# A change to a kernel

A Trainium2 kernel in raw Bass. Each change is traced through the code before it is run; then its result is given, and at the end why.

## The inputs

From the reference program:

~~~python
D_MODEL = 2048
BATCH = 1
SEQ = 256
DEPTH = 1
CHUNK = 128
A_GROUPS = 8
A_WIDTH = 1024
A_GROUP_DIM = A_WIDTH // A_GROUPS
B_HEADS = 8
B_HEAD_DIM = 128
B_WIDTH = B_HEADS * B_HEAD_DIM
Q_BLOCK = 128
N_EXPERTS = 32
TOP_K = 4
D_EXPERT = 512
SWIGLU_LIMIT = 7.0
SWIGLU_ALPHA = 1.702
DEEPNORM_ALPHA = (2.0 * DEPTH) ** 0.25
DEEPNORM_BETA = (8.0 * DEPTH) ** -0.25
LN_EPS = 1e-5
NEG_INF = -1e30
IN_SPLITS = (A_WIDTH, 2 * A_WIDTH, 2 * A_WIDTH + B_WIDTH, 2 * A_WIDTH + 2 * B_WIDTH,
             2 * A_WIDTH + 3 * B_WIDTH, 2 * A_WIDTH + 3 * B_WIDTH + B_HEADS,
             2 * A_WIDTH + 3 * B_WIDTH + B_HEADS + D_MODEL)
IN_COLS = 2 * A_WIDTH + 3 * B_WIDTH + B_HEADS + 2 * D_MODEL
kernel_name = "hybrid_sgu_fox_moe_deepnorm_adaln"
_drawn_inputs = setup_inputs
def setup_inputs(seed: int = 0) -> dict:
    key = jax.random.key(seed)
    ks = jax.random.split(key, 24)
    L, D, E, F = DEPTH, D_MODEL, N_EXPERTS, D_EXPERT
    def nrm(k, shape, scale):
        return jax.random.normal(k, shape, jnp.float32) * scale
    tril = jnp.tril(jnp.ones((CHUNK, CHUNK), jnp.float32))
    return {
        "x": nrm(ks[0], (BATCH, SEQ, D), 1.0),
        "c": nrm(ks[1], (BATCH, D), 1.0),
        "w_ada": nrm(ks[2], (L, D, 6 * D), 0.1 * D ** -0.5),
        "b_ada": nrm(ks[3], (L, 6 * D), 0.02),
        "w_in": nrm(ks[4], (L, D, IN_COLS), D ** -0.5),
        "b_f": 2.0 + nrm(ks[5], (L, B_HEADS), 0.5),
        "sgu_ln_g": 1.0 + nrm(ks[6], (L, A_GROUPS, A_GROUP_DIM), 0.02),
        "spatial_w": tril * nrm(ks[7], (L, A_GROUPS, CHUNK, CHUNK), CHUNK ** -0.5),
        "spatial_b": 1.0 + nrm(ks[8], (L, A_GROUPS, CHUNK), 0.02),
        "w_proj_a": nrm(ks[9], (L, A_WIDTH, D), A_WIDTH ** -0.5),
        "w_proj_b": nrm(ks[10], (L, B_WIDTH, D), B_WIDTH ** -0.5),
        "w_o": nrm(ks[11], (L, D, D), DEEPNORM_BETA * D ** -0.5),
        "ln1_g": 1.0 + nrm(ks[12], (L, D), 0.02),
        "ln1_b": nrm(ks[13], (L, D), 0.02),
        "router_w": nrm(ks[14], (L, D, E), D ** -0.5),
        "router_b": nrm(ks[15], (L, E), 0.01),
        "w_gate": nrm(ks[16], (L, E, D, F), D ** -0.5),
        "b_gate": nrm(ks[17], (L, E, F), 0.02),
        "w_up": nrm(ks[18], (L, E, D, F), D ** -0.5),
        "b_up": nrm(ks[19], (L, E, F), 0.02),
        "w_down": nrm(ks[20], (L, E, F, D), DEEPNORM_BETA * F ** -0.5),
        "b_down": nrm(ks[21], (L, E, D), 0.02),
        "ln2_g": 1.0 + nrm(ks[22], (L, D), 0.02),
        "ln2_b": nrm(ks[23], (L, D), 0.02),
    }
def setup_inputs(seed=0):
    import zlib
    import numpy as np
    out = dict(_drawn_inputs(seed))
    spreads = {}
    factors = {'sgu_ln_g': 5.105,
     'spatial_b': 7.315,
     'router_b': 2.717,
     'b_gate': 8.0,
     'b_up': 8.0,
     'b_down': 6.401,
     'ln2_g': 2.831,
     'ln2_b': 2.879}
    for name, (base, spread) in spreads.items():
        noise = np.random.default_rng([zlib.crc32(name.encode()), seed]).standard_normal(out[name].shape)
        drawn = base * np.exp(spread * noise) if base else spread * noise
        out[name] = __import__('jax').numpy.asarray(drawn.astype(out[name].dtype))
    for name, factor in factors.items():
        out[name] = (out[name] * factor).astype(out[name].dtype)
    return out
~~~

## The kernel

This version passes the check below. Parts that the changes do not touch are left out, as marked.

~~~python
from contextlib import ExitStack
import concourse.bass as bass
from concourse import mybir
F32 = mybir.dt.float32
F32R = mybir.dt.float32r
I32 = mybir.dt.int32
U32 = mybir.dt.uint32
ALU = mybir.AluOpType
ACT = mybir.ActivationFunctionType
AX = mybir.AxisListType
P = 128
D = 2048
SEQ = 256
TB = SEQ // P
KD = D // P
AW = 1024
HEADS = 8
E = 32
# ... lines 19 to 27 left out
COLS = 512
# ... lines 29 to 32 left out
GA = 10
GG = 8
F_COL = GA * COLS
RAW_SLOTS = 6
EXP_SLOTS = 8
# ... lines 38 to 41 left out
KPU = 4
PAIRS = E // 2
KB = 1024
U_, V_, Q_, K_, VB_ = 0, AW, 2 * AW, 3 * AW, 4 * AW
NADA1 = 2 * KD
NPROJ = D // COLS
def layer(nc, A, mod_dram, x1_dram, out):
    ctx = ExitStack()
    with ctx:
        def sem(name):
            return ctx.enter_context(nc.semaphore(name))
# ... lines 53 to 56 left out
        def place(name, shape, dt=F32, at=None):
            size = 4
            for n in shape[1:]:
                size *= n
            size = (size + 31) // 32 * 32
            if at is None:
                at = cursor[0]
                cursor[0] += size
            assert at + size <= room, (name, at + size, room)
            return nc.alloc_sbuf_tensor_at(name, shape, dt, offset=base + at)
        raw = [place(f"raw{s}", [P, KPU, COLS]) for s in range(RAW_SLOTS)]
        x = place("x", [P, TB, D])
# ... lines 69 to 92 left out
        hT = place("hT", [P, KD, SEQ])
        zA = place("zA", [P, TB, F_COL])
        zG = place("zG", [P, TB, GG * COLS])
        acc = place("acc", [P, 4, D])
        tmp = place("tmp", [P, 2, 1536])
        condT = place("condT", [P, KD])
        bada2 = place("bada2", [64, P])
        modrow = place("modrow", [64, P])
# ... lines 101 to 112 left out
        o_hT = phase
        o_zA = o_hT + 16 * KB
        o_zG = o_zA + 40 * KB
        o_acc = o_zG + 32 * KB
        o_tmp = o_acc + 32 * KB
        o_end = o_tmp + 12 * KB
        acc1 = place("acc1", [P, 2, D], at=o_zG)
        mask3 = place("mask3", [P, 3, P])
        cumT = place("cumT", [HEADS, SEQ])
        probs = tmp[:, 1, :].rearrange("p (h c) -> p h c", h=4)
        probsT = tmp[:, 0, :].rearrange("p (h c) -> p h c", h=4)
        wsT = tmp[:, 0, 0:HEADS * P].rearrange("p (g t) -> p g t", g=HEADS)
        lng = tmp[:, 1, 0:AW]
        ws_raw = place("ws_raw", [P, HEADS, P], at=o_acc)
        c_rows = place("c_rows", [KD, P], at=o_acc + 4 * KB)
        bada_rows = place("bada_rows", [2 * KD, P], at=o_acc + 5 * KB)
# ... lines 129 to 134 stand in the diff
        h2T = place("h2T", [P, KD, SEQ], at=o_zG + 16 * KB)
        rw = place("rw", [P, KD, E], at=o_tmp)
        bdown = place("bdown", [E, D], at=o_hT + 112 * KB)
        logit = place("logit", [P, TB, E], at=o_tmp + 2 * KB)
        mask = place("mask", [P, TB, E], at=o_tmp + 2 * KB + 256)
# ... lines 140 to 145 left out
        combT = place("combT", [E, SEQ], at=o_hT + 136 * KB)
        N96 = OVER * E
        o_over = o_hT + 16 * KB
        pc96 = place("pc96", [P, 2 * TB, N96], at=o_over)
        mask96 = place("mask96", [P, TB, N96], at=o_over + 2 * KB)
        pc96T = place("pc96T", [N96, 2 * SEQ], at=o_over + 3 * KB)
# ... lines 152 to 156 left out
        out_acc = place("out_acc", [P, TB, D], at=o_hT + 16 * KB)
        hi = [place(f"hi{s}", [P, KPU, COLS], F32R, at=o_hT + (32 + 8 * s) * KB) for s in range(HI_SLOTS)]
        lo = [place(f"lo{s}", [P, KPU, COLS], F32R, at=o_hT + o * KB) for s, o in enumerate((0, 8, 64, 72))]
        raw += [place(f"raw{6 + s}", [P, KPU, COLS], at=o_hT + o * KB) for s, o in enumerate((104, 80))]
        y = place("y", [P, D], at=o_hT + 112 * KB)
        hsel = place("hsel", [P, KD, P], F32R, at=o_hT + 120 * KB)
        gu_sb = place("gu_sb", [P, 2, FE], at=o_hT + 128 * KB)
        gate_up_T = gu_sb[:, 0, :]
        act = place("act", [P, FC * SLOTS], at=o_hT + 132 * KB)
        sel = place("sel", [P, TB, P], at=o_hT + 133 * KB)
        selw = place("selw", [P, TB, P], at=o_hT + 134 * KB)
        selwT = place("selwT", [P, SEQ], at=o_hT + 135 * KB)
        pair = place("pair", [P, KD, P], at=RAW_SLOTS * 8 * KB)
        x1_back = place("x1_back", [P, D], at=o_hT + 56 * KB)
        g2_row, ln2g, ln2b = [place(f"row_{n}", [P, D], at=o_hT + (32 + 8 * i) * KB) for i, n in enumerate(["g2", "ln2g", "ln2b"])]
        bank = ctx.enter_context(nc.psum_tensor("bank", [P, 8, COLS], F32))
# ... lines 173 to 175 left out
        landed = [sem(f"landed{s}") for s in range(EXP_SLOTS)]
# ... lines 177 to 196 left out
        ada2_done = sem("ada2_done")
# ... lines 198 to 200 left out
        main_used = sem("main_used")
# ... lines 202 to 217 left out
        scores_done = sem("scores_done")
        max_done = sem("max_done")
        exp_done = sem("exp_done")
        probs_done = sem("probs_done")
        pT_done = sem("pT_done")
# ... lines 223 to 228 stand in the diff
        cols2_copied = sem("cols2_copied")
        modT_done = sem("modT_done")
        modrow_done = sem("modrow_done")
        mod_stored = sem("mod_stored")
        merged_done = sem("merged_done")
        mT_done = sem("mT_done")
        mT_copied = sem("mT_copied")
        row_in = {n: sem(f"in_{n}") for n in ("g1", "ln1g", "ln1b", "sc2", "sh2", "rw", "rb", "bdown", "g2", "ln2g", "ln2b")}
# ... lines 237 to 296 left out
        def win_unit(g, u, gates=False):
            col = g * COLS + (HEADS if gates else 0)
            return A["w_in"][0, u * COLS:(u + 1) * COLS, bass.ds(col, COLS)].rearrange("(k p) f -> p k f", p=P)
        def square_unit(w, n, u):
            return w[0, u * COLS:(u + 1) * COLS, n * COLS:(n + 1) * COLS].rearrange("(k p) f -> p k f", p=P)
        def gu_unit(e, i):
            w = A["w_gate"] if i % 2 == 0 else A["w_up"]
            r = (i // 2) * KPU * P
            return w[0, e, r:r + KPU * P, :].rearrange("(k p) f -> p k f", p=P)
        def down_unit(e, c):
            return A["w_down"][0, e, c * P:(c + 1) * P, :].rearrange("p (n f) -> p n f", n=KPU)
        def flat(slot):
            return slot[:, :, :].rearrange("p k f -> p (k f)")
        MAIN_FILLS = NADA1 // RAW_SLOTS
        ADA_FILLS = NADA1 // RAW_SLOTS + 1
# ... lines 312 to 319 left out
        EXP_FILLS = [ADA_FILLS + 2 * KD] * 2 + [MAIN_FILLS + GA + GG + 2 * NPROJ] * 4 + [0] * 2
        GM = GA + GG
        block = ctx.enter_context(nc.Block())
        @block.sync
        def _(sp):
            def ada1_load(i, m):
                sp.dma_start(flat(raw[m]), ada_unit(3 * i + m // 2, m % 2)).then_inc(landed[m], 16)
            for m in range(RAW_SLOTS):
                ada1_load(0, m)
            with sp.Fori(1, NADA1 // RAW_SLOTS) as i:
                for m in range(RAW_SLOTS):
                    sp.wait_ge(ada1_done, i * RAW_SLOTS + m - 5)
                    ada1_load(i, m)
            for m in range(2):
                sp.wait_ge(ada1_done, NADA1 - 2 + m - 5)
                ada1_load(NADA1 // RAW_SLOTS, m)
            def mixer_loads(g, gates, ada):
                first = isinstance(g, int) and g == 0
                for u in range(4):
                    if first:
                        sp.wait_ge(ada1_done, NADA1 - RAW_SLOTS + u + 1)
                    else:
                        sp.wait_ge(main_used, 4 * g + u - 3)
                    sp.dma_start(raw[2 + u][:, :, :], win_unit(g, u, gates)).then_inc(landed[2 + u], 16)
                    if ada:
                        j = u
                        if first and j < 2:
                            sp.wait_ge(ada1_done, NADA1 - 1 + j)
                        else:
                            sp.wait_ge(ada2_done, 4 * g + j - 1)
                        sp.dma_start(flat(raw[j % 2]), ada_unit(g, 2 + j)).then_inc(landed[j % 2], 16)
            mixer_loads(0, False, True)
            with sp.Fori(1, GA) as g:
                mixer_loads(g, False, True)
            for g in range(GA, GM):
                mixer_loads(g, True, g < KD)
            for n in range(NPROJ):
                for u in range(4):
                    sp.wait_ge(main_used, 4 * (GM + n) + u - 3)
                    w = A["w_proj_a"] if u < 2 else A["w_proj_b"]
                    sp.dma_start(raw[2 + u][:, :, :], square_unit(w, n, u % 2)).then_inc(landed[2 + u], 16)
            for n in range(NPROJ):
                for u in range(4):
                    sp.wait_ge(main_used, 4 * (GM + NPROJ + n) + u - 3)
# ... lines 364 to 375 stand in the diff
            for i in range(GU // 2):
                sp.wait_ge(lo_ready, i + 1)
                task_load(i, gu_unit(1, i))
            def expert_of(X):
                return sp.value_load(task_i[0:1, bass.ds(X, 1)], min_val=0, max_val=E - 1)
            def await_slot(X, j):
                if j in DOWN_BEHIND:
                    sp.wait_ge(down_used, X * FC + (DOWN_BEHIND[j] + 1))
                else:
                    sp.wait_ge(lo_ready, X * GU + LO_BEHIND[j])
            def turn_loads(X, m, plan):
                experts = {k: expert_of(X + k) for k in sorted({k for k, _ in plan.values()})}
                for j, (k, i) in plan.items():
                    await_slot(X, j)
                    if (k == -1 and i == 0) or (k == 1 and i < 2):
                        sp.sem_inc(loads_begun, 1)
                    task_load((TURN * (m + 1) + j) % EXP_SLOTS, down_unit(experts[k], i) if k == -1 else gu_unit(experts[k], i))
            sp.wait_ge(tables_done, 1)
            turns = sp.value_load(turns_i[0:1, 0:1], min_val=PAIRS - 1, max_val=PAIRS - 1 + EXTRA // 2)
            with sp.Fori(0, turns) as q:
# ... lines 396 to 400 left out
            for c, j in enumerate(TAIL_DOWN):
                await_slot(last, j)
                if c == 0:
                    sp.sem_inc(loads_begun, 1)
                task_load((TURN + j) % EXP_SLOTS, down_unit(e, c))
            sp.wait_ge(unit_used, last * GU + GU)
            for name, dst, src in [("g2", g2_row, mod_dram[3 * KD:4 * KD, :].rearrange("k c -> (k c)")),
                                   ("ln2g", ln2g, A["ln2_g"][0, :]), ("ln2b", ln2b, A["ln2_b"][0, :])]:
                sp.dma_start(dst[:, :], src.partition_broadcast(P)).then_inc(row_in[name], 16)
            sp.wait_ge(x1_stored, 16)
            sp.dma_start(x1_back[:, :], x1_dram[:, :]).then_inc(x1_loaded, 16)
            for tb in range(TB):
                sp.wait_ge(out_ready, tb + 1)
                sp.dma_start(out[0, tb * P:(tb + 1) * P, :], out_acc[:, tb, :]).then_inc(out_stored, 16)
            sp.wait_ge(out_stored, 16 * TB)
        @block.gpsimd
        def _(pool):
            steps = [0]
            def chain(ins):
                steps[0] += 1
                ins.then_inc(pool_step, 1)
                pool.wait_ge(pool_step, steps[0])
# ... lines 423 to 440 left out
            for b in range(OVER):
                rows = slice(b * E, (b + 1) * E)
# ... lines 443 to 454 left out
            pool.wait_ge(modrow_done, 1)
            pool.dma_start(mod_dram[:, :], modrow[:, :]).then_inc(mod_stored, 16)
            pool.wait_ge(mod_stored, 16)
            pool.wait_ge(main_used, 4 * (GM + NPROJ))
            for name, dst, src in [("g1", g1_row, mod_dram[0:KD, :].rearrange("k c -> (k c)")),
# ... lines 460 to 463 left out
                if name == "ln1b":
                    pool.wait_ge(mT_done, 2 * NPROJ)
                pool.dma_start(dst[:, :], src.partition_broadcast(P)).then_inc(row_in[name], 16)
            pool.dma_start(rw[:, :, :], A["router_w"][0].rearrange("(k p) e -> p k e", p=P)).then_inc(row_in["rw"], 16)
            pool.dma_start(rb_row[:, :], A["router_b"][0:1, :]).then_inc(row_in["rb"], 16)
            pool.dma_start(bdown[:, :], A["b_down"][0]).then_inc(row_in["bdown"], 16)
# ... lines 470 to 473 left out
            for n in range(4):
                pool.memset(y[:, n * COLS:(n + 1) * COLS], 0.0).then_inc(y_filled, 1)
        @block.tensor
        def _(pe):
# ... lines 478 to 507 left out
            def main_unit(G, u):
                pe.wait_ge(landed[2 + u], (G + MAIN_FILLS + 1) * 16)
            def group(G, lhsT, banks):
                for u in range(4):
                    main_unit(G, u)
                    if isinstance(G, int) and G == 0:
                        pe.wait_ge(h_done, 4 * (u + 1))
                    for tb in range(TB):
                        for kk in range(KPU):
                            last = pe.matmul(bank[:, banks[tb], :], lhsT[:, u * KPU + kk, tb * P:(tb + 1) * P],
                                             raw[2 + u][:, kk, :], start=(u == 0 and kk == 0),
                                             stop=(u == 3 and kk == KPU - 1))
                    last.then_inc(main_used, 1)
            def win_group(G, parity):
                if not (isinstance(G, int) and G < 2):
                    pe.wait_ge(z_copied, G * 2 - 2)
                group(G, hT, [2 * parity, 2 * parity + 1])
# ... lines 525 to 531 left out
            for tb in range(TB):
                for k in range(KD):
                    pe.matmul(bank[:, 4, tb * HEADS:(tb + 1) * HEADS], hT[:, k, tb * P:(tb + 1) * P], wf[:, k, :],
# ... lines 535 to 537 left out
            def qkT(half):
                for h in range(4 * half, 4 * half + 4):
# ... lines 540 to 546 left out
                    for i, off in enumerate((Q_, Q_, K_, K_)):
                        last = T(bank[:, b, i * P:(i + 1) * P], zA[:, i % 2, off + h * P:off + (h + 1) * P])
                    last.then_inc(qkT_done, 1)
            def sgu():
# ... lines 551 to 553 left out
                for g in range(HEADS):
                    pe.matmul(bank[:, 4 + g // 2, (g % 2) * SEQ:(g % 2 + 1) * SEQ], wsT[:, g, :],
                              zA[:, 0:TB, V_ + g * P:V_ + (g + 1) * P], start=True, stop=True).then_inc(sgu_done, 1)
            def cumulate():
# ... lines 558 to 561 left out
                pe.matmul(bank[:, 4, HEADS:2 * HEADS], ones[:, :], l0, start=True, stop=False)
                pe.matmul(bank[:, 4, HEADS:2 * HEADS], tri_incl[:, :], l1, start=False, stop=True)
                pe.matmul(bank[0:HEADS, 5, 0:P], l0, tri_incl[:, :], start=True, stop=True)
                pe.matmul(bank[0:HEADS, 5, P:SEQ], l0, ones[:, :], start=True, stop=False)
                pe.matmul(bank[0:HEADS, 5, P:SEQ], l1, tri_incl[:, :], start=False, stop=True).then_inc(cum_done, 1)
            def scores(half):
# ... lines 568 to 573 stand in the diff
                        o = bank[:, 4 + hh, tb * P:tb * P + (tb + 1) * P]
                        pe.matmul(o, zA[:, tb, Q_ + h * P:Q_ + (h + 1) * P], zA[:, 0:tb + 1, K_ + h * P:K_ + (h + 1) * P],
                                  start=True, stop=False)
                        last = pe.matmul(o, ident[0:HEADS, h:h + 1].to_broadcast([HEADS, P]), cumT[:, 0:(tb + 1) * P],
                                         start=False, stop=True)
                    last.then_inc(scores_done, 1)
            def probsT_of(half):
                for hh in range(4):
                    pe.wait_ge(probs_done, 4 * half + hh + 1)
# ... lines 583 to 585 left out
            def oT(half):
                for hh in range(4):
                    h = 4 * half + hh
                    pe.wait_ge(pT_copied, h + 1)
                    pe.matmul(bank[:, 4 + hh, 0:SEQ], zA[:, 0, VB_ + h * P:VB_ + (h + 1) * P], probsT[:, hh, 0:SEQ],
                              start=True, stop=False)
                    pe.matmul(bank[:, 4 + hh, P:SEQ], zA[:, 1, VB_ + h * P:VB_ + (h + 1) * P], probsT[:, hh, SEQ:3 * P],
                              start=False, stop=True).then_inc(oT_done, 1)
            def yaT():
                pe.wait_ge(z_copied, 2 * GM)
                for b in range(4):
                    for i in range(4):
                        tb, c = i // 2, 2 * b + i % 2
                        last = T(bank[:, b, i * P:(i + 1) * P], zA[:, tb, U_ + c * P:U_ + (c + 1) * P])
                    last.then_inc(yaT_done, 1)
            after = {10: [lambda: qkT(0)], 11: [lambda: qkT(1)], 12: [sgu], 13: [cumulate], 14: [lambda: scores(0)],
                     15: [lambda: probsT_of(0)], 16: [lambda: oT(0), lambda: scores(1)],
                     17: [lambda: probsT_of(1), yaT, lambda: oT(1)]}
            for G in range(GA, GM):
                win_group(G, G % 2)
# ... lines 606 to 633 stand in the diff
                pe.wait_ge(merged_done, 2 * (n + 1))
                for b in range(2):
                    for i in range(4):
                        k, tb = 2 * b + i // 2, i % 2
                        last = T(bank[:, s + b, i * P:(i + 1) * P], zG[:, tb, n * COLS + k * P:n * COLS + (k + 1) * P])
                    last.then_inc(mT_done, 1)
            for n in range(NPROJ):
                project(n)
                if n == 0:
                    pe.wait_ge(cols2_copied, 1)
                    T(bank[0:4 * KD, 6, 0:P], modcol[:, :]).then_inc(modT_done, 1)
                if n:
                    mergedT(n - 1)
            mergedT(NPROJ - 1)
# ... lines 648 to 656 stand in the diff
                for b in range(4):
                    for i in range(4):
                        k = 4 * b + i
                        last = T(bank[:, 4 * tb + b, i * P:(i + 1) * P], h2[:, tb, k * P:(k + 1) * P])
                    last.then_inc(h2T_done, 1)
            for tb in range(TB):
                pe.wait_ge(h2T_copied, 4 * (tb + 1))
                if tb == 0:
                    pe.wait_ge(row_in["rw"], 16)
                    pe.wait_ge(row_in["rb"], 16)
# ... lines 667 to 689 left out
            def gather(g, pieces):
                for b in pieces:
# ... lines 692 to 695 left out
                    for c in range(4 * b, 4 * b + 4):
                        for tb in range(TB):
                            last = pe.matmul(bank[:, 6 + b % 2, (c % 4) * P:(c % 4 + 1) * P], h2[:, tb, c * P:(c + 1) * P],
# ... lines 699 to 708 left out
            def gate_and_up(X, i):
# ... lines 710 to 714 left out
                for kk in range(KPU):
                    for part in (hi[i % HI_SLOTS], lo[i % LO_SLOTS]):
                        last = pe.matmul(bank[:, i % 2, :], hsel[:, (i // 2) * KPU + kk, :], part[:, kk, :],
                                         start=(i < 2 and kk == 0 and part is hi[i % HI_SLOTS]),
                                         stop=(i >= GU - 2 and kk == KPU - 1 and part is lo[i % LO_SLOTS]))
# ... lines 720 to 726 left out
            def scatter(q, pieces):
                for i in pieces:
# ... lines 729 to 731 left out
                    pe.matmul(bank[:, 7 if i % 2 == 0 else 6, :], selwT[:, tb * P:(tb + 1) * P],
                              y[:, n * COLS:(n + 1) * COLS], start=True, stop=True).then_inc(scattered, 1)
# ... lines 734 to 738 left out
            def down(X, q, off, c):
# ... lines 740 to 743 left out
                pe.wait_ge(landed[s], (q * 3 + (off // EXP_SLOTS + EXP_FILLS[s] + 1)) * 16)
# ... lines 745 to 790 left out
            pe.wait_ge(row_in["bdown"], 16)
            for i in range(GU):
# ... lines 793 to 796 left out
                pe.matmul(bank[:, 4 + i % 2, :], combT[:, tb * P:(tb + 1) * P],
                          bdown[:, n * COLS:(n + 1) * COLS], start=True, stop=True).then_inc(bias_done, 1)
# ... lines 799 to 819 left out
        def _(act_):
            def copy(dst, src, **k):
                return act_.activation(dst, src, ACT.Copy, **k)
            act_.dma_start(c_rows[:, :], A["c"][0, :].rearrange("(k p) -> k p", p=P)).then_inc(c_loaded, 16)
            for dst, src in ((bada_rows[:, :], A["b_ada"][0, 0:2 * D].rearrange("(k p) -> k p", p=P)),
# ... lines 825 to 829 left out
                             (bada2[:, :], A["b_ada"][0, 2 * D:6 * D].rearrange("(k p) -> k p", p=P))):
# ... lines 831 to 833 left out
            act_.dma_start(wf[:, :, :], A["w_in"][0, :, F_COL:F_COL + HEADS].rearrange("(k p) f -> p k f", p=P)).then_inc(wf_loaded, 16)
            act_.wait_ge(cT_done, 1)
            copy(cT[:, 0, :], bank[:, 0, 0:KD]).then_inc(sig_c, 1)
            act_.activation(cT[:, 1, :], bank[:, 0, 0:KD], ACT.Sigmoid).then_inc(sig_c, 1)
            act_.wait_ge(rowsT_done, 1)
            copy(wsT[:, 0:4, :], bank[:, 2, :]).then_inc(rowsT_copied, 1)
            copy(wsT[:, 4:8, :], bank[:, 3, :]).then_inc(rowsT_copied, 1)
            copy(badaT[:, :], bank[:, 1, 0:2 * KD])
            copy(bsT[:, :], bank[:, 1, 32:32 + HEADS])
            copy(bgu[:, :, 0:FC], bank[:, 1, P:2 * P].rearrange("p (e c) -> p e c", e=E))
            copy(bgu[:, :, FC:2 * FC], bank[:, 1, 2 * P:3 * P].rearrange("p (e c) -> p e c", e=E)).then_inc(rowsT_copied, 1)
            for b in range(8):
                act_.wait_ge(xT_done, b + 1)
                copy(hT[:, 2 * b:2 * b + 2, :], bank[:, (4 + b) % 8, :]).then_inc(xT_copied, 1)
            def z_out(G, parity, dst, func):
                act_.wait_ge(main_used, G * 4 + 4)
                for tb in range(TB):
                    act_.activation(dst(tb), bank[:, 2 * parity + tb, :], func).then_inc(z_copied, 1)
            def zA_cols(G):
                return lambda tb: zA[:, tb, bass.ds(G * COLS, COLS)]
            with act_.Fori(0, 2) as i:
                for parity in range(2):
                    G = i * 2 + parity
# ... lines 857 to 861 left out
            with act_.Fori(3, 5) as i:
                for parity in range(2):
                    G = i * 2 + parity
# ... lines 865 to 871 left out
            def gate_out(G):
                z_out(G, G % 2, lambda tb: zG[:, tb, (G - GA) * COLS:(G - GA + 1) * COLS], ACT.Sigmoid)
            def qkT_out(half):
                for h in range(4 * half, 4 * half + 4):
                    act_.wait_ge(qkT_done, h + 1)
                    copy(zA[:, 0:TB, Q_ + h * P:Q_ + (h + 1) * P], bank[:, 4 + h % 4, 0:SEQ].rearrange("p (t c) -> p t c", t=TB),
                         scale=SCALE).then_inc(qkT_copied, 1)
                    copy(zA[:, 0:TB, K_ + h * P:K_ + (h + 1) * P], bank[:, 4 + h % 4, SEQ:2 * SEQ].rearrange("p (t c) -> p t c", t=TB)
                         ).then_inc(qkT_copied, 1)
            def cum_out():
                act_.wait_ge(cum_done, 1)
                copy(cum[:, :], bank[:, 4, 0:2 * HEADS]).then_inc(cum_copied, 1)
                copy(cumT[:, :], bank[0:HEADS, 5, 0:SEQ], scale=-1.0).then_inc(cum_copied, 1)
            def exps(half):
                act_.wait_ge(max_done, half + 1)
# ... lines 887 to 890 left out
                                    accum_out=sums[:, 2 * hh + 1:2 * hh + 2]).then_inc(exp_done, 1)
            def pT_out(half):
                for hh in range(4):
                    act_.wait_ge(pT_done, 4 * half + hh + 1)
                    copy(probsT[:, hh, :], bank[:, 4 + hh, 0:3 * P]).then_inc(pT_copied, 1)
# ... lines 896 to 908 stand in the diff
            qkT_out(1)
            gate_out(12)
            gate_out(13)
            cum_out()
            gate_out(14)
# ... lines 914 to 917 left out
            oT_out(0)
            exps(1)
            gate_out(17)
            pT_out(1)
            yaT_out()
# ... lines 923 to 932 stand in the diff
            for tb in range(TB):
                for b in range(4):
                    act_.wait_ge(h2T_done, 4 * tb + b + 1)
                    copy(h2T[:, 4 * b:4 * b + 4, tb * P:(tb + 1) * P],
                         bank[:, 4 * tb + b, :].rearrange("p (k c) -> p k c", k=4)).then_inc(h2T_copied, 1)
            def hi_part(X, i, off, q=0):
                s = off % EXP_SLOTS
                act_.wait_ge(landed[s], (q * 3 + (off // EXP_SLOTS + EXP_FILLS[s] + 1)) * 16)
                if not (isinstance(X, int) and X == 0 and i < HI_SLOTS):
                    act_.wait_ge(unit_used, X * GU + (i + 1 - HI_SLOTS))
                copy(hi[i % HI_SLOTS][:, :, :], raw[s][:, :, :]).then_inc(hi_ready, 1)
# ... lines 944 to 951 left out
            copy(combT[:, :], bank[0:E, 2, 0:SEQ]).then_inc(combT_copied, 1)
            def pair_out(g, pieces=range(4)):
                for b in pieces:
                    act_.wait_ge(gathered, g * 4 + (b + 1))
                    copy(pair[:, 4 * b:4 * b + 4, :], bank[:, 6 + b % 2, :]).then_inc(pair_copied, 1)
            def tokens_hi(g, half):
                act_.wait_ge(pair_copied, g * 4 + 4)
                for b in range(2):
                    copy(hsel[:, 8 * b:8 * b + 8, 0:SLOTS], pair[:, 8 * b:8 * b + 8, half * SLOTS:(half + 1) * SLOTS]
                         ).then_inc(hsel_hi, 1)
            def rows_of(X, i):
                act_.wait_ge(unit_used, X * GU + (GU - 1 + i))
                copy(gu_sb[:, i, :], bank[:, i, :]).then_inc(gu_copied, 1)
# ... lines 965 to 967 left out
            def weights_out(q):
                act_.wait_ge(selwT_done, q + 1)
                copy(selwT[:, :], bank[:, 7, 0:SEQ]).then_inc(selwT_filled, 1)
            def rows_down(X, half):
                act_.wait_ge(down_used, X * FC + FC)
                for n in range(4):
                    copy(y[half * SLOTS:(half + 1) * SLOTS, n * COLS:(n + 1) * COLS],
# ... lines 975 to 1033 left out
        def _(dve):
            steps = [0]
            def chain(ins):
                steps[0] += 1
                ins.then_inc(dve_step, 1)
                dve.wait_ge(dve_step, steps[0])
# ... lines 1040 to 1042 left out
            def add_unit(dst, slot, k, done):
                return dve.scalar_tensor_tensor(out=dst, in0=flat(slot), scalar=condT[:, k], in1=dst,
                                                op0=ALU.mult, op1=ALU.add).then_inc(done, 1)
            def ada1(i, m):
# ... lines 1047 to 1049 left out
                dve.wait_ge(landed[m], (i + 1) * 16)
# ... lines 1051 to 1060 left out
            dve.tensor_tensor(mod1[:, 0:KD], bank[:, 0, 0:KD], badaT[:, 0:KD], ALU.add).then_inc(mod1_done, 1)
            dve.scalar_tensor_tensor(out=mod1[:, KD:2 * KD], in0=bank[:, 0, KD:2 * KD], scalar=1.0, in1=badaT[:, KD:2 * KD],
                                     op0=ALU.add, op1=ALU.add).then_inc(mod1_done, 1)
            dve.wait_ge(mod1_done, 2)
            dve.wait_ge(xT_copied, 8)
            for k in range(KD):
                dve.tensor_scalar(hT[:, k, :], hT[:, k, :], mod1[:, KD + k:KD + k + 1], mod1[:, k:k + 1],
                                  ALU.mult, ALU.add).then_inc(h_done, 1)
            def ada2(k):
                for j in range(4):
                    if not (isinstance(k, int) and k == 0):
                        dve.wait_ge(ada2_done, k * 4 + j - 3)
                    dve.wait_ge(landed[j % 2], (k * 2 + j // 2 + ADA_FILLS + 1) * 16)
# ... lines 1074 to 1079 left out
            for tb in range(TB):
                for g in range(HEADS):
                    dve.bn_stats(st[:, tb * HEADS + g, :], zA[:, tb, V_ + g * P:V_ + (g + 1) * P]).then_inc(v_stat, 1)
# ... lines 1083 to 1086 left out
            dve.tensor_scalar(mv[:, :, 1], mv[:, :, 1], EPS, None, ALU.add).then_inc(v_var, 1)
# ... lines 1088 to 1091 left out
            for tb in range(TB):
                for g in range(HEADS):
                    v = zA[:, tb, V_ + g * P:V_ + (g + 1) * P]
                    i = tb * HEADS + g
                    ins = dve.tensor_scalar(v, v, mv[:, i, 0:1], rstd[:, i:i + 1], ALU.subtract, ALU.mult)
                ins.then_inc(vn_done, 1)
            for tb in range(TB):
# ... lines 1099 to 1101 left out
                v = zA[:, tb, V_:V_ + AW]
# ... lines 1103 to 1107 left out
            dve.tensor_tensor(lf[:, :], lf[:, :], lt[:, :], ALU.subtract).then_inc(lf_done, 2)
            def gate_u():
                for g in range(HEADS):
                    dve.wait_ge(sgu_done, g + 1 if g % 2 else g + 2)
                    u = zA[:, 0:TB, U_ + g * P:U_ + (g + 1) * P]
                    dve.scalar_tensor_tensor(out=u, in0=bank[:, 4 + g // 2, (g % 2) * SEQ:(g % 2 + 1) * SEQ].rearrange("p (t c) -> p t c", t=TB),
                                             scalar=bsT[:, g:g + 1], in1=u, op0=ALU.add, op1=ALU.mult).then_inc(ya_done, 1)
            def maxima(half):
                if half:
                    dve.wait_ge(pT_done, 4)
                for hh in range(4):
                    h = 4 * half + hh
                    dve.wait_ge(scores_done, h + 1)
                    dve.scalar_tensor_tensor(out=probs[:, hh, 0:P], in0=bank[:, 4 + hh, 0:P], scalar=cum[:, h:h + 1],
                                             in1=mask3[:, 0, :], op0=ALU.add, op1=ALU.add).then_inc(scored, 1)
                    dve.scalar_tensor_tensor(out=probs[:, hh, P:3 * P], in0=bank[:, 4 + hh, P:3 * P], scalar=cum[:, HEADS + h:HEADS + h + 1],
                                             in1=mask3[:, 1:3, :].rearrange("p b c -> p (b c)"), op0=ALU.add, op1=ALU.add).then_inc(scored, 1)
                for hh in range(4):
                    dve.wait_ge(scored, 8 * half + 2 * hh + 2)
                    dve.tensor_reduce(mx[:, 0, 2 * hh:2 * hh + 1], probs[:, hh, 0:P], AX.X, ALU.max).then_inc(scored_max, 1)
                    dve.tensor_reduce(mx[:, 0, 2 * hh + 1:2 * hh + 2], probs[:, hh, P:3 * P], AX.X, ALU.max).then_inc(scored_max, 1)
                dve.wait_ge(scored_max, 8 * half + 8)
                dve.tensor_scalar(mx[:, 1, :], mx[:, 0, :], -1.0, None, ALU.mult).then_inc(max_done, 1)
            def normalise(half):
                dve.wait_ge(exp_done, 8 * (half + 1))
# ... lines 1133 to 1138 left out
            ada2(11)
            ada2(12)
            gate_u()
            ada2(13)
            ada2(14)
            dve.wait_ge(cum_copied, 2)
# ... lines 1145 to 1155 stand in the diff
                    gb = zG[:, tb, D + n * COLS:D + (n + 1) * COLS]
                    dve.tensor_tensor(ga, bank[:, 4 * (n % 2) + tb, :], ga, ALU.mult).then_inc(gated, 1)
                    dve.tensor_tensor(gb, bank[:, 4 * (n % 2) + 2 + tb, :], gb, ALU.mult).then_inc(gated, 1)
                for tb in range(TB):
                    ga = zG[:, tb, n * COLS:(n + 1) * COLS]
# ... lines 1161 to 1169 stand in the diff
                    chain(dve.scalar_tensor_tensor(out=t, in0=g1_row[:, cols], scalar=1.0, in1=bank[:, 2 * (n % 2) + tb, :],
                                                   op0=ALU.add, op1=ALU.mult))
                    dve.scalar_tensor_tensor(out=x[:, tb, cols], in0=x[:, tb, cols], scalar=ALPHA, in1=t,
                                             op0=ALU.mult, op1=ALU.add).then_inc(res_done, 1)
# ... lines 1174 to 1183 stand in the diff
                    for tb in range(TB):
                        dve.wait_ge(res_done, 2 * n + tb + 1)
                        chain(dve.bn_stats(st[:, 4 * tb + n, :], x[:, tb, cols]))
            def norm_stats(t, tb, var, pieces=range(4)):
                for i in pieces:
                    ins = dve.bn_stats(st[:, 4 * tb + i, :], t[:, tb, i * COLS:(i + 1) * COLS])
                chain(ins)
                chain(dve.bn_aggr(mv[:, tb, :], st[:, 4 * tb:4 * tb + 4, :].rearrange("p a b -> p (a b)")))
                dve.tensor_scalar(mv[:, tb, 1:2], mv[:, tb, 1:2], EPS, None, ALU.add).then_inc(var, 1)
            def normalise_rows(t, tb, std):
# ... lines 1194 to 1196 left out
                chain(dve.tensor_scalar(row, row, mv[:, tb, 0:1], rstd[:, tb:tb + 1], ALU.subtract, ALU.mult))
            def gain_and_shift(dst, row, gain, shift):
                chain(dve.tensor_tensor(dst, row, gain[:, :], ALU.mult))
                return dve.tensor_tensor(dst, dst, shift[:, :], ALU.add)
            dve.wait_ge(res_done, 2 * NPROJ)
            for tb in range(TB):
                norm_stats(x, tb, var1, [NPROJ - 1])
            for tb in range(TB):
                normalise_rows(x, tb, std1)
                gain_and_shift(h2[:, tb, :], x[:, tb, :], sc2_row, sh2_row).then_inc(h2_done, 1)
            for tb in range(TB):
# ... lines 1208 to 1216 left out
                for i in range(TOPK):
# ... lines 1218 to 1221 left out
                    else:
                        chain(dve.tensor_scalar(onehot[:, :], *hot, None, ALU.is_equal))
                        chain(dve.tensor_tensor(mask[:, tb, :], mask[:, tb, :], onehot[:, :], ALU.add))
                        chain(dve.scalar_tensor_tensor(out=comb[:, tb, 0:E], in0=onehot[:, :], scalar=topw[:, tb, i:i + 1],
                                                       in1=comb[:, tb, 0:E], op0=ALU.mult, op1=ALU.add))
# ... lines 1227 to 1234 left out
            def lo_part(X, i, off):
                dve.wait_ge(hi_ready, X * GU + (i + 1))
                dve.tensor_tensor(lo[i % LO_SLOTS][:, :, :], raw[off % EXP_SLOTS][:, :, :], hi[i % HI_SLOTS][:, :, :].bitcast(F32),
                                  ALU.subtract).then_inc(lo_ready, 1)
# ... lines 1239 to 1268 left out
            gain_and_shift(x[:, 0, :], x[:, 0, :], ln1g, ln1b).then_inc(x1_done, 1)
            lo_part(0, 1, 1)
            lo_part(0, 2, 2)
            gain_and_shift(x[:, 1, :], x[:, 1, :], ln1g, ln1b).then_inc(x1_done, 1)
# ... lines 1273 to 1284 left out
            def tokens_lo(X, half):
                for b in range(2):
                    dve.wait_ge(hsel_hi, X * 2 + (b + 1))
                    dve.tensor_tensor(hsel[:, 8 * b:8 * b + 8, SLOTS:P], pair[:, 8 * b:8 * b + 8, half * SLOTS:(half + 1) * SLOTS],
                                      hsel[:, 8 * b:8 * b + 8, 0:SLOTS].bitcast(F32), ALU.subtract).then_inc(hsel_lo, 1)
            def add_back(q, pieces=range(8)):
                for i in pieces:
# ... lines 1292 to 1294 left out
                    dve.tensor_tensor(o, o, bank[:, 7 if i % 2 == 0 else 6, :], ALU.add).then_inc(scatter_added, 1)
            def activate(X, e):
# ... lines 1297 to 1299 left out
                dve.tensor_tensor(gate_up_T.rearrange("p (c s) -> p c s", s=SLOTS),
                                  bank[:, 6, :].rearrange("p (c s) -> p c s", s=SLOTS), bias, ALU.add).then_inc(biased, 1)
# ... lines 1302 to 1306 left out
                dve.scalar_tensor_tensor(out=u, in0=u, scalar=1.0, in1=g, op0=ALU.add, op1=ALU.mult).then_inc(gate_up, 1)
# ... lines 1308 to 1342 left out
            for i in range(GU):
# ... lines 1344 to 1346 left out
                dve.tensor_copy(out_acc[:, tb, n * COLS:(n + 1) * COLS], bank[:, 4 + i % 2, :]).then_inc(bias_copied, 1)
# ... lines 1348 to 1363 left out
            for name in ("g2", "ln2g", "ln2b"):
                dve.wait_ge(row_in[name], 16)
# ... lines 1366 to 1394 left out
~~~

## The check

Each version is built for the chip and then run in the instruction-level simulator with its race detector on. The run must end, and the outputs must be finite and agree with the reference within bounds. A version can fail by a data race, a semaphore race, a deadlock, NaN or inf, wrong values, a read of memory that it has not written, or a refusal by the build. The simulator fills memory that was never written with NaN and refuses most reads of bytes that still belong to an earlier tile.

## Change 1, to the kernel above

~~~diff
--- before.py
+++ after.py
@@ -129,6 +129,11 @@
         bs_rows = place("bs_rows", [HEADS, P], at=o_acc + 6 * KB)
         bg_rows = place("bg_rows", [P, P], at=o_acc + 7 * KB)
         bu_rows = place("bu_rows", [P, P], at=o_acc + 8 * KB)
+        zAr = place("zAr", [P, TB, F_COL], F32R, at=o_zA)
+        mT_hi = place("mT_hi", [P, KD, SEQ], F32R, at=o_hT)
+        mT_lo = place("mT_lo", [P, KD, SEQ], F32R, at=o_acc)
+        w_hi = [place(f"w_hi{s}", [P, KPU, COLS], F32R, at=8 * s * KB) for s in range(2)]
+        w_lo = [place(f"w_lo{s}", [P, KPU, COLS], F32R, at=o_acc + o * KB) for s, o in enumerate((16, 36))]
         g1_row, ln1g, sc2_row, sh2_row, ln1b = [
             place(f"row_{n}", [P, D], at=o_zA + i * 8 * KB) for n, i in (("g1", 0), ("ln1g", 1), ("sc2", 2), ("sh2", 3), ("ln1b", 5))]
         h2 = place("h2", [P, TB, D], at=o_acc)
@@ -223,6 +228,11 @@
         pT_copied = sem("pT_copied")
         oT_done = sem("oT_done")
         oT_copied = sem("oT_copied")
+        oT_lo = sem("oT_lo")
+        yaT_lo = sem("yaT_lo")
+        w_hi_ready = sem("w_hi_ready")
+        w_lo_ready = sem("w_lo_ready")
+        mT_lo_done = sem("mT_lo_done")
         yaT_done = sem("yaT_done")
         yaT_copied = sem("yaT_copied")
         cols2_done = sem("cols2_done")
@@ -364,12 +374,8 @@
                     sp.dma_start(raw[2 + u][:, :, :], square_unit(A["w_o"], n, u)).then_inc(landed[2 + u], 16)
             def task_load(s, src):
                 sp.dma_start(raw[s][:, :, :], src).then_inc(landed[s], 16)
-            sp.wait_ge(ada2_done, 4 * KD)
+            sp.wait_ge(main_used, 4 * (GM + 2 * NPROJ))
             for i in range(GU):
-                if 2 <= i < RAW_SLOTS:
-                    sp.wait_ge(main_used, 4 * (GM + 2 * NPROJ) - RAW_SLOTS + i + 1)
-                if i == RAW_SLOTS:
-                    sp.wait_ge(cols2_done, 1)
                 if i == RAW_SLOTS + 1:
                     sp.wait_ge(logit_done, TB)
                 task_load(i, gu_unit(0, i))
@@ -568,6 +574,7 @@
                 pe.wait_ge(cum_copied, 2)
                 if half:
                     pe.wait_ge(oT_copied, 4)
+                    pe.wait_ge(oT_lo, 4)
                 for hh in range(4):
                     h = 4 * half + hh
                     for tb in range(TB):
@@ -606,28 +613,39 @@
                 for stage in after[G]:
                     stage()
             pe.wait_ge(oT_copied, 8)
+            pe.wait_ge(oT_lo, 8)
             pe.wait_ge(ada2_done, 4 * KD)
             for j in range(4):
                 for k in range(KD):
                     last = pe.matmul(bank[:, 7, j * KD + k:j * KD + k + 1], acc[:, j, k * P:(k + 1) * P], ones[:, 0:1],
                                      start=True, stop=True)
             last.then_inc(cols2_done, 1)
+            def split_unit(n, u):
+                pe.wait_ge(w_hi_ready, n + 1)
+                pe.wait_ge(w_lo_ready, n + 1)
+            def three_products(o, n, kk, a_hi, a_lo, start, stop):
+                pe.matmul(o, a_hi, w_hi[n % 2][:, kk, :], start=start, stop=False)
+                pe.matmul(o, a_hi, w_lo[n % 2][:, kk, :], start=False, stop=False)
+                return pe.matmul(o, a_lo, w_hi[n % 2][:, kk, :], start=False, stop=stop)
             def project(n):
                 s = 4 * (n % 2)
                 if n == 0:
                     pe.wait_ge(yaT_copied, 4)
+                    pe.wait_ge(yaT_lo, 4)
                 if n == 1:
                     pe.wait_ge(modrow_done, 1)
                 if n >= 2:
                     pe.wait_ge(mT_copied, 2 * (n - 1))
+                    pe.wait_ge(mT_lo_done, 2 * (n - 1))
                 for u in range(4):
-                    main_unit(GM + n, u)
-                    off = V_ if u < 2 else Q_
+                    split_unit(4 * n + u, u)
+                    off, off_lo = (V_, U_) if u < 2 else (Q_, K_)
                     for tb in range(TB):
                         for kk in range(KPU):
                             c = (u % 2) * KPU + kk
-                            last = pe.matmul(bank[:, s + 2 * (u // 2) + tb, :], zA[:, tb, off + c * P:off + (c + 1) * P],
-                                             raw[2 + u][:, kk, :], start=(c == 0), stop=(c == 7))
+                            last = three_products(bank[:, s + 2 * (u // 2) + tb, :], 4 * n + u, kk,
+                                                  zAr[:, tb, off + c * P:off + (c + 1) * P],
+                                                  zAr[:, tb, off_lo + c * P:off_lo + (c + 1) * P], c == 0, c == 7)
                     last.then_inc(main_used, 1)
             def mergedT(n):
                 s = 4 * (n % 2)
@@ -648,9 +666,18 @@
             for n in range(NPROJ):
                 if n == 0:
                     pe.wait_ge(mT_copied, 2 * NPROJ)
+                    pe.wait_ge(mT_lo_done, 2 * NPROJ)
                 if n >= 2:
                     pe.wait_ge(res_done, 2 * (n - 1))
-                group(GM + NPROJ + n, hT, [2 * (n % 2), 2 * (n % 2) + 1])
+                for u in range(4):
+                    split_unit(4 * (NPROJ + n) + u, u)
+                    for tb in range(TB):
+                        for kk in range(KPU):
+                            k = u * KPU + kk
+                            last = three_products(bank[:, 2 * (n % 2) + tb, :], 4 * (NPROJ + n) + u, kk,
+                                                  mT_hi[:, k, tb * P:(tb + 1) * P], mT_lo[:, k, tb * P:(tb + 1) * P],
+                                                  k == 0, k == KD - 1)
+                    last.then_inc(main_used, 1)
             pe.wait_ge(res_done, 2 * NPROJ)
             for tb in range(TB):
                 pe.wait_ge(h2_done, tb + 1)
@@ -896,13 +923,20 @@
             def oT_out(half):
                 for h in range(4 * half, 4 * half + 4):
                     act_.wait_ge(oT_done, h + 1)
-                    copy(zA[:, 0:TB, Q_ + h * P:Q_ + (h + 1) * P],
+                    copy(zAr[:, 0:TB, Q_ + h * P:Q_ + (h + 1) * P],
                          bank[:, 4 + h % 4, 0:SEQ].rearrange("p (t c) -> p t c", t=TB)).then_inc(oT_copied, 1)
             def yaT_out():
                 for b in range(4):
                     act_.wait_ge(yaT_done, b + 1)
-                    copy(zA[:, 0:TB, V_ + 2 * b * P:V_ + 2 * (b + 1) * P],
+                    copy(zAr[:, 0:TB, V_ + 2 * b * P:V_ + 2 * (b + 1) * P],
                          bank[:, b, :].rearrange("p (t c) -> p t c", t=TB)).then_inc(yaT_copied, 1)
+            def w_hi_part(n):
+                act_.wait_ge(landed[2 + n % 4], (GM + n // 4 + MAIN_FILLS + 1) * 16)
+                if n == 0:
+                    act_.wait_ge(ada2_done, 4 * KD)
+                if n >= 2:
+                    act_.wait_ge(main_used, 4 * GM + n - 1)
+                copy(w_hi[n % 2][:, :, :], raw[2 + n % 4][:, :, :]).then_inc(w_hi_ready, 1)
             gate_out(10)
             qkT_out(0)
             gate_out(11)
@@ -923,10 +957,20 @@
             oT_out(1)
             act_.wait_ge(cols2_done, 1)
             copy(modcol[:, :], bank[:, 7, 0:4 * KD]).then_inc(cols2_copied, 1)
-            for n in range(NPROJ):
+            def mT_out(n):
                 for b in range(2):
                     act_.wait_ge(mT_done, 2 * n + b + 1)
-                    copy(hT[:, 4 * n + 2 * b:4 * n + 2 * b + 2, :], bank[:, 4 * (n % 2) + b, :]).then_inc(mT_copied, 1)
+                    copy(mT_hi[:, 4 * n + 2 * b:4 * n + 2 * b + 2, :], bank[:, 4 * (n % 2) + b, :]).then_inc(mT_copied, 1)
+            for i in range(2):
+                w_hi_part(i)
+            for n in range(NPROJ):
+                for i in range(4 * n + 2, 4 * n + 6):
+                    w_hi_part(i)
+                if n:
+                    mT_out(n - 1)
+            mT_out(NPROJ - 1)
+            for i in range(4 * NPROJ + 2, 8 * NPROJ):
+                w_hi_part(i)
             for tb in range(TB):
                 act_.wait_ge(var1, tb + 1)
                 act_.activation(rstd[:, tb:tb + 1], mv[:, tb, 1:2], ACT.Sqrt).then_inc(std1, 1)
@@ -1145,11 +1189,39 @@
             maxima(0)
             ada2(15)
             normalise(0)
+            def oT_lo_part(half):
+                for h in range(4 * half, 4 * half + 4):
+                    dve.wait_ge(oT_copied, h + 1)
+                    dve.tensor_tensor(zAr[:, 0:TB, K_ + h * P:K_ + (h + 1) * P],
+                                      bank[:, 4 + h % 4, 0:SEQ].rearrange("p (t c) -> p t c", t=TB),
+                                      zAr[:, 0:TB, Q_ + h * P:Q_ + (h + 1) * P].bitcast(F32), ALU.subtract).then_inc(oT_lo, 1)
+            def w_lo_part(n):
+                dve.wait_ge(w_hi_ready, n + 1)
+                dve.tensor_tensor(w_lo[n % 2][:, :, :], raw[2 + n % 4][:, :, :], w_hi[n % 2][:, :, :].bitcast(F32),
+                                  ALU.subtract).then_inc(w_lo_ready, 1)
+            oT_lo_part(0)
             maxima(1)
             normalise(1)
+            for b in range(4):
+                dve.wait_ge(yaT_copied, b + 1)
+                dve.tensor_tensor(zAr[:, 0:TB, U_ + 2 * b * P:U_ + 2 * (b + 1) * P],
+                                  bank[:, b, :].rearrange("p (t c) -> p t c", t=TB),
+                                  zAr[:, 0:TB, V_ + 2 * b * P:V_ + 2 * (b + 1) * P].bitcast(F32), ALU.subtract).then_inc(yaT_lo, 1)
+            oT_lo_part(1)
+            dve.wait_ge(cols2_done, 1)
+            for i in range(2):
+                w_lo_part(i)
             dve.wait_ge(modT_done, 1)
             dve.tensor_tensor(modrow[:, :], bank[0:4 * KD, 6, 0:P], bada2[:, :], ALU.add).then_inc(modrow_done, 1)
+            def mT_lo_part(n):
+                for b in range(2):
+                    dve.wait_ge(mT_copied, 2 * n + b + 1)
+                    rows = slice(4 * n + 2 * b, 4 * n + 2 * b + 2)
+                    dve.tensor_tensor(mT_lo[:, rows, :], bank[:, 4 * (n % 2) + b, :].rearrange("p (k c) -> p k c", k=2),
+                                      mT_hi[:, rows, :].bitcast(F32), ALU.subtract).then_inc(mT_lo_done, 1)
             for n in range(NPROJ):
+                for i in range(4 * n + 2, 4 * n + 6):
+                    w_lo_part(i)
                 dve.wait_ge(main_used, 4 * (GM + n + 1))
                 for tb in range(TB):
                     ga = zG[:, tb, n * COLS:(n + 1) * COLS]
@@ -1161,9 +1233,15 @@
                     gb = zG[:, tb, D + n * COLS:D + (n + 1) * COLS]
                     dve.wait_ge(gated, 4 * n + 2 * tb + 2)
                     dve.tensor_tensor(ga, ga, gb, ALU.add).then_inc(merged_done, 1)
-            dve.wait_ge(row_in["g1"], 16)
+                if n:
+                    mT_lo_part(n - 1)
+            mT_lo_part(NPROJ - 1)
             for n in range(NPROJ):
+                for i in range(4 * (NPROJ + n) + 2, min(4 * (NPROJ + n) + 6, 8 * NPROJ)):
+                    w_lo_part(i)
                 dve.wait_ge(main_used, 4 * (GM + NPROJ + n + 1))
+                if n == 0:
+                    dve.wait_ge(row_in["g1"], 16)
                 for tb in range(TB):
                     t = zG[:, tb, D + n * COLS:D + (n + 1) * COLS]
                     cols = slice(n * COLS, (n + 1) * COLS)
@@ -1174,10 +1252,10 @@
                 if n == 0:
                     for name in ("ln1g", "sc2", "sh2", "ln1b"):
                         dve.wait_ge(row_in[name], 16)
-                    dve.wait_ge(cols2_done, 1)
-                    chain(dve.scalar_tensor_tensor(out=h2[:, 0, :], in0=sc2_row[:, :], scalar=1.0, in1=ln1b[:, :],
+                    t = zG[:, 0, D:2 * D]
+                    chain(dve.scalar_tensor_tensor(out=t, in0=sc2_row[:, :], scalar=1.0, in1=ln1b[:, :],
                                                    op0=ALU.add, op1=ALU.mult))
-                    chain(dve.tensor_tensor(sh2_row[:, :], sh2_row[:, :], h2[:, 0, :], ALU.add))
+                    chain(dve.tensor_tensor(sh2_row[:, :], sh2_row[:, :], t, ALU.add))
                     chain(dve.scalar_tensor_tensor(out=sc2_row[:, :], in0=sc2_row[:, :], scalar=1.0, in1=ln1g[:, :],
                                                    op0=ALU.add, op1=ALU.mult))
                 if n < NPROJ - 1:
~~~

### Trace

1. The diff in order.
 - Placements: `zAr` is an F32R name for zA. `mT_hi` is at `o_hT`, `mT_lo` at `o_acc`. `w_hi` is at 0 and 8 KiB (raw[0], raw[1]). `w_lo` is at `o_acc` + 16 and + 36 KiB.
 - Semaphores: `oT_lo`, `yaT_lo`, `w_hi_ready`, `w_lo_ready`, `mT_lo_done`.
 - SP: one wait on `main_used` replaces three waits before the expert loads.
 - PE: `scores(1)` and the point before cols2 wait on `oT_lo`; project and the w_o groups become three products per block, behind `split_unit`.
 - ACT: `oT_out` and `yaT_out` write `zAr`; `w_hi_part` is new; `mT_out` is interleaved with it.
 - DVE: `oT_lo_part`, the yaT low parts, `w_lo_part` and `mT_lo_part` are new; the g1 wait moves; the sc2/ln1b scratch moves from h2 to `zG[:, 0, D:2 * D]`.

2. Bytes of the weight splits. Does `w_hi` overwrite raw[0]/raw[1] while they hold ada data? The last ada unit is consumed by DVE and counted in `ada2_done`; `w_hi_part(0)` waits for `4 * KD` = 64, and part 1 follows on ACT. `w_lo[0]` covers `o_acc` + 16..24 KiB, which is acc[:, 2, :]; its last reader is the cols2 matmul, and DVE waits `cols2_done`. `w_lo[1]` covers `o_tmp` + 4..12 KiB, holding part of probsT and all of probs; PE reached cols2 only after `oT_copied` 8, so both were already read. `rw` is `o_tmp` + 0..2 and `bdown` is `o_acc` + 24..32, both clear of `w_lo`.

3. Attention low parts. Is K still needed when DVE overwrites it? `oT_lo_part(0)` writes K_ of heads 0..3 after `oT_copied`, which lies behind oT(0), the probs and `scores(0)`. `scores(1)` reads heads 4..7 only. Banks 4..7 are rewritten by `scores(1)` after `pe.wait_ge(oT_lo, 4)`. DVE reads each bank only after ACT's copy of that bank has incremented `oT_copied`, so the two do not collide. Head 7 in the second half follows the same pattern with 8.

4. yaT low parts. Block b writes U_ columns 2b*P..2(b+1)*P. Bank b's transposes read c = 2b and 2b+1, the same columns, and completed before `yaT_copied` b+1. `project(0)` writes banks 0..3 after `yaT_copied` 4 and `yaT_lo` 4.

5. Operands. Each new `tensor_tensor` has at most one PSUM input; the SBUF ones start at partition 0 throughout. The three products use F32R names on both sides, written by ACT or DVE under those names. `.bitcast(F32)` serves the subtraction reads.

6. Orders around the split units. PE for n = 0, units u = 0..3: `split_unit(4 * n + u, u)` waits `w_hi_ready` and `w_lo_ready` for 1, 2, 3, 4. ACT does `w_hi_part(0)` and `(1)`, then in its loop n = 0 parts 2..5. Part 2 needs `landed[4]` and `main_used` >= 4*18 + 1 = 73, the count after unit 0. ACT is then free to reach `w_hi_ready` = 3 and 4 (part 3 needs 74).

7. The DVE side of the same units. Printed order:
 - `dve.wait_ge(cols2_done, 1)`
 - `for i in range(2): w_lo_part(i)`, so `w_lo_ready` = 2
 - `dve.wait_ge(modT_done, 1)`, then the modrow add
 - `for n in range(NPROJ): for i in range(4 * n + 2, 4 * n + 6): w_lo_part(i)`
 
 Who increments `modT_done`? On PE, `T(bank[0:4 * KD, 6, 0:P], modcol[:, :]).then_inc(modT_done, 1)`, which stands after `project(n)` in the trip n == 0. Does `project(0)` finish with only two low parts? Unit 0 passes (1, 1), unit 1 passes (2, 2). Unit 2 executes `pe.wait_ge(w_lo_ready, 3)`. The third increment is `w_lo_part(2)`, which DVE's stream places after its wait on `modT_done`. PE issues its instructions in order, so the transpose cannot be reached before unit 2.

8. Is there another way out of that ring? The printed lines have no other increment of `modT_done` and none of `w_lo_ready` outside `w_lo_part`. Before the change `project(0)` waited only for loads and `yaT_copied`, and depended on nothing DVE did after the modT wait; now it does. ACT cannot help: it copies modcol before its first `w_hi_part`, but the PE transpose is the blocked item. So PE sits at `w_lo_ready` >= 3 with value 2, and DVE at `modT_done` >= 1 with value 0. ACT then stops at `w_hi_part(4)`, which needs `main_used` 75 while it stands at 74. Pool stops at `modrow_done`, SP at `main_used`. Every schedule meets this.

9. Remaining places. SP's single wait for `main_used` = 4*(18+8) = 104 covers raw[2..5], `w_hi` and `w_lo[0]` under raw[6] (`o_hT` + 104 KiB = `o_acc` + 16 KiB). raw[7] keeps its `logit_done` wait. `mT_lo` shares bytes with h2; h2 is first written after `res_done` 8, behind all w_o products, and the scratch moved to zG[:, 0, D:2D], whose gate values were already consumed by DVE at merging. The bank reuse by `project(2)` and `(3)` waits both `mT_copied` and `mT_lo_done`: `mT_out(0)` is placed in ACT's trip n = 1, after parts 6..9, and part 9 needs `main_used` 80, the end of `project(1)`; `mergedT(0)` follows that on PE, so this order closes.

10. Weighing. Up to the first projection the new reads and writes are ordered by the quoted waits, and no illegal operand or overlapping placement appears. The fault met first is the ring in steps 7 and 8: PE's third projection unit needs a low part that DVE produces only after a transpose which PE issues after that unit. It depends on no timing and no left-out line was needed to form it. The forecast is a hang with PE and DVE waiting on each other.

Verdict before the run: it deadlocks (chance of passing: 3 in 100).

### Result

The version deadlocked.

~~~text
DeadlockException: Deadlock detected!
simulate(): machine quiescent with 53 timeline(s) still parked — deadlock:
  core 0 I-1901: parked on SemWait { wait: SyncWait { sync_type: semaphore, id: 163, ant_name: Some("w_lo_ready"), wait_mode: sem_ge_imm, wait_value: Some(3), wait_reg: None }, receive_overhead_ns: 29 }
  core 0 I-1918: parked on Devic
~~~

## Trying a fix

Steps 7 and 8 found this fault. The message's I-1901, parked on `w_lo_ready` with wait value 3, is PE's third projection unit; the text is cut before the second instruction's wait. A repair must remove the dependence of `modT_done` on `project(0)`. Issuing the transpose first does so, since it needs only `cols2_copied`.

~~~diff
--- before.py
+++ after.py
@@ -656,9 +656,8 @@
                         last = T(bank[:, s + b, i * P:(i + 1) * P], zG[:, tb, n * COLS + k * P:n * COLS + (k + 1) * P])
                     last.then_inc(mT_done, 1)
+            pe.wait_ge(cols2_copied, 1)
+            T(bank[0:4 * KD, 6, 0:P], modcol[:, :]).then_inc(modT_done, 1)
             for n in range(NPROJ):
                 project(n)
-                if n == 0:
-                    pe.wait_ge(cols2_copied, 1)
-                    T(bank[0:4 * KD, 6, 0:P], modcol[:, :]).then_inc(modT_done, 1)
                 if n:
                     mergedT(n - 1)
~~~

ACT copies `modcol` before any weight split, so PE reaches the transpose and DVE passes `modT_done` without a projection. Bank 6 is free: PE has waited for `oT_copied` and `oT_lo` at 8, `project(0)` uses banks 0 to 3, and `project(1)` still waits for `modrow_done`. The later split, merge and mT counts close in order. What remains is a hidden race or a dependence in a left-out line. Chance of passing: 85 in 100.

The patched version passed the check.

The run confirms that, with the transpose ahead of `project(0)`, the program ends with the right outputs; it was not run on a chip. The patch cures the fault and gives up nothing: ACT already copies `modcol` before `w_hi_part(0)`, which `project(0)` awaits. The "must" in the sentence on the repair, before the patch, is too strong: `dve.wait_ge(modT_done, 1)` before `w_lo_part(2)` is the ring's other edge, and moving it behind `w_lo_part(3)` is another place to mend.

## Why change 1 failed

The rule comes from the code: each engine runs its stream in order, and two waits deadlock when each one's only producer stands behind the other. Before the change `project(0)` waited for loads through `main_unit`, not for this DVE work.

A chip would hang too: the Trainium skill, in "Debugging Trainium Hangs", lists unsatisfiable semaphore waits as a cause (not run).

The trace in hindsight. The forecast was right. Step 7 decided it, with step 8 closing the other ways out. Recounting the `main_used` figures 73, 74, 75, 80 and 104 gives the same numbers. The message shows PE's side of the ring of steps 7 and 8, and the pass of the patched version bears out DVE's side, which the cut message does not show. The pass of the patched version, which keeps the overlays, low parts and bank reuse of steps 2 to 5 and 9, agrees with what those steps conclude, in the simulator; it settles nothing about the chip. The trace named no second fault, and the run showed none.

To carry over. When a change makes one engine wait for something that another engine produces, walk both streams with counts, and check that no wait on the producing engine, standing ahead of a needed piece, is met only by something the waiting engine issues after its wait for that piece.
